# A change to a kernel

A Trainium2 kernel in raw Bass. Each change is traced through the code before it is run; then its result is given, and at the end why.

## The reference

~~~python
import jax, jax.numpy as jnp
from jax import lax
import numpy as np
D_MODEL = 1024
BATCH = 1
SEQ = 512
DEPTH = 2
GRID_W = 64
CTX_LEN = 256
N_MIXERS = 2
N_HEADS = 16
HEAD_DIM = D_MODEL // N_HEADS
WIN_ROWS = 8
WIN_COLS = 16
CONV_WIDTH = 3
MLP_MULT = 4
D_FF = MLP_MULT * D_MODEL
N_CONV_LAYERS = (DEPTH + 1) // 2
N_ATTN_LAYERS = DEPTH // 2
RMS_EPS = 1e-6
NEG_INF = -1e30
ATTN_SCALE = HEAD_DIM ** -0.5
kernel_name = "hybrid_conv_natten_dit_block"
def rmsnorm(x, g):
    xf = x.astype(jnp.float32)
    inv = lax.rsqrt(jnp.mean(xf * xf, axis=-1, keepdims=True) + RMS_EPS)
    return (xf * inv).astype(x.dtype) * g
def ada_terms(cond, w, b):
    m = jax.nn.silu(cond) @ w + b
    return jnp.split(m[..., None, :], 6, axis=-1)
def modulate(h, shift, scale):
    return h * (1.0 + scale) + shift
def squared_relu_mlp(h, w1, w2):
    return jnp.square(jax.nn.relu(h @ w1)) @ w2
def depthwise_conv_centred(u, w):
    pad = CONV_WIDTH // 2
    L = u.shape[1]
    up = jnp.pad(u, ((0, 0), (pad, pad), (0, 0)))
    out = up[:, 0:L] * w[0]
    for j in range(1, CONV_WIDTH):
        out = out + up[:, j:j + L] * w[j]
    return out
def short_conv_mixer(h, w_in, w_conv, w_out):
    b_gate, c_gate, v = jnp.split(h @ w_in, 3, axis=-1)
    return (b_gate * depthwise_conv_centred(c_gate * v, w_conv)) @ w_out
def split_heads(t):
    B, L, _ = t.shape
    return t.reshape(B, L, N_HEADS, HEAD_DIM).transpose(0, 2, 1, 3)
def merge_heads(t):
    B, H, L, dh = t.shape
    return t.transpose(0, 2, 1, 3).reshape(B, L, H * dh)
def dense_ctx_attention(qc, kc, vc):
    s = jnp.einsum('bhqd,bhkd->bhqk', qc, kc).astype(jnp.float32) * ATTN_SCALE
    p = jax.nn.softmax(s, axis=-1).astype(vc.dtype)
    return jnp.einsum('bhqk,bhkd->bhqd', p, vc)
def neighbourhood_latent_attention(q, k, v, kc, vc, rpb):
    B, H, S, dh = q.shape
    rows = S // GRID_W
    kh = min(WIN_ROWS, rows)
    q = q.reshape(B, H, rows, GRID_W, dh) * ATTN_SCALE
    k = k.reshape(B, H, rows, GRID_W, dh)
    v = v.reshape(B, H, rows, GRID_W, dh)
    cols = jnp.arange(GRID_W)
    col_start = jnp.clip(cols - WIN_COLS // 2, 0, GRID_W - WIN_COLS)
    col_mask = (cols[None, :] >= col_start[:, None]) & (cols[None, :] < col_start[:, None] + WIN_COLS)
    dc = jnp.clip(cols[None, :] - cols[:, None] + (WIN_COLS - 1), 0, 2 * WIN_COLS - 2)
    def one_row(r):
        rs = jnp.clip(r - kh // 2, 0, rows - kh)
        q_r = lax.dynamic_index_in_dim(q, r, axis=2, keepdims=False)
        k_rb = lax.dynamic_slice_in_dim(k, rs, kh, axis=2)
        v_rb = lax.dynamic_slice_in_dim(v, rs, kh, axis=2)
        dr = rs + jnp.arange(kh) - r + (WIN_ROWS - 1)
        bias = rpb[:, dr[:, None, None], dc[None, :, :]].transpose(0, 2, 1, 3)
        s_loc = jnp.einsum('bhqd,bhrkd->bhqrk', q_r, k_rb).astype(jnp.float32) + bias.astype(jnp.float32)
        s_loc = jnp.where(col_mask[None, None, :, None, :], s_loc, NEG_INF)
        s_ctx = jnp.einsum('bhqd,bhkd->bhqk', q_r, kc).astype(jnp.float32)
        s_all = jnp.concatenate([s_loc.reshape(B, H, GRID_W, kh * GRID_W), s_ctx], axis=-1)
        p = jax.nn.softmax(s_all, axis=-1).astype(v.dtype)
        p_loc = p[..., :kh * GRID_W].reshape(B, H, GRID_W, kh, GRID_W)
        p_ctx = p[..., kh * GRID_W:]
        return (jnp.einsum('bhqrk,bhrkd->bhqd', p_loc, v_rb)
                + jnp.einsum('bhqk,bhkd->bhqd', p_ctx, vc))
    out = lax.map(one_row, jnp.arange(rows))
    return out.transpose(1, 0, 3, 2, 4).reshape(B, S, H * dh)
def neighbourhood_attention_mixer(h, hc, w_qkv, rpb, w_out, with_ctx_queries):
    D = h.shape[-1]
    q, k, v = [split_heads(t) for t in jnp.split(h @ w_qkv, 3, axis=-1)]
    if with_ctx_queries:
        qc, kc, vc = [split_heads(t) for t in jnp.split(hc @ w_qkv, 3, axis=-1)]
    else:
        kc, vc = [split_heads(t) for t in jnp.split(hc @ w_qkv[:, D:], 2, axis=-1)]
    y = neighbourhood_latent_attention(q, k, v, kc, vc, rpb) @ w_out
    yc = merge_heads(dense_ctx_attention(qc, kc, vc)) @ w_out if with_ctx_queries else None
    return y, yc
def setup_inputs(seed: int = 0) -> dict:
    key = jax.random.key(seed)
    ks = jax.random.split(key, 17)
    D = D_MODEL
    def nrm(k, shape, s):
        return jax.random.normal(k, shape, jnp.float32) * s
    return {
        "x": nrm(ks[0], (BATCH, SEQ, D), 1.0),
        "c": nrm(ks[1], (BATCH, D), 1.0),
        "ctx": nrm(ks[2], (BATCH, CTX_LEN, D), 1.0),
        "c_ctx": nrm(ks[3], (D,), 1.0),
        "norm1_g": 1.0 + nrm(ks[4], (DEPTH, D), 0.02),
        "norm2_g": 1.0 + nrm(ks[5], (DEPTH, D), 0.02),
        "ada_w": nrm(ks[6], (DEPTH, D, 6 * D), D ** -0.5),
        "ada_b": nrm(ks[7], (DEPTH, 6 * D), 0.01),
        "conv_in_w": nrm(ks[8], (N_CONV_LAYERS, D, 3 * D), D ** -0.5),
        "conv_w": nrm(ks[9], (N_CONV_LAYERS, CONV_WIDTH, D), CONV_WIDTH ** -0.5),
        "conv_out_w": nrm(ks[10], (N_CONV_LAYERS, D, D), D ** -0.5),
        "attn_qkv_w": nrm(ks[11], (N_ATTN_LAYERS, D, 3 * D), D ** -0.5),
        "attn_rpb": nrm(ks[12], (N_ATTN_LAYERS, N_HEADS, 2 * WIN_ROWS - 1, 2 * WIN_COLS - 1), 0.1),
        "attn_out_w": nrm(ks[13], (N_ATTN_LAYERS, D, D), D ** -0.5),
        "mlp_w1": nrm(ks[14], (DEPTH, D, D_FF), D ** -0.5),
        "mlp_w2": nrm(ks[15], (DEPTH, D_FF, D), D_FF ** -0.5),
        "final_g": 1.0 + nrm(ks[16], (D,), 0.02),
    }
def reference(x, c, ctx, c_ctx, norm1_g, norm2_g, ada_w, ada_b, conv_in_w, conv_w, conv_out_w,
              attn_qkv_w, attn_rpb, attn_out_w, mlp_w1, mlp_w2, final_g):
    for i in range(DEPTH):
        last = i == DEPTH - 1
        j = i // N_MIXERS
        sh1, sc1, gt1, sh2, sc2, gt2 = ada_terms(c, ada_w[i], ada_b[i])
        csh1, csc1, cgt1, csh2, csc2, cgt2 = ada_terms(c_ctx, ada_w[i], ada_b[i])
        h = modulate(rmsnorm(x, norm1_g[i]), sh1, sc1)
        if i % N_MIXERS == 0:
            y = short_conv_mixer(h, conv_in_w[j], conv_w[j], conv_out_w[j])
            if not last:
                hc = modulate(rmsnorm(ctx, norm1_g[i]), csh1, csc1)
                yc = short_conv_mixer(hc, conv_in_w[j], conv_w[j], conv_out_w[j])
        else:
            hc = modulate(rmsnorm(ctx, norm1_g[i]), csh1, csc1)
            y, yc = neighbourhood_attention_mixer(h, hc, attn_qkv_w[j], attn_rpb[j], attn_out_w[j],
                                                  with_ctx_queries=not last)
        x = x + gt1 * y
        x = x + gt2 * squared_relu_mlp(modulate(rmsnorm(x, norm2_g[i]), sh2, sc2), mlp_w1[i], mlp_w2[i])
        if not last:
            ctx = ctx + cgt1 * yc
            ctx = ctx + cgt2 * squared_relu_mlp(modulate(rmsnorm(ctx, norm2_g[i]), csh2, csc2),
                                                mlp_w1[i], mlp_w2[i])
    return rmsnorm(x, final_g)
_drawn_inputs = setup_inputs
def setup_inputs(seed=0):
    import zlib
    import numpy as np
    out = dict(_drawn_inputs(seed))
    spreads = {}
    factors = {'norm2_g': 3.351, 'attn_rpb': 64.0, 'final_g': 23.506, 'ctx': 64.0, 'c_ctx': 8.0}
    for name, (base, spread) in spreads.items():
        noise = np.random.default_rng([zlib.crc32(name.encode()), seed]).standard_normal(out[name].shape)
        drawn = base * np.exp(spread * noise) if base else spread * noise
        out[name] = __import__('jax').numpy.asarray(drawn.astype(out[name].dtype))
    for name, factor in factors.items():
        out[name] = (out[name] * factor).astype(out[name].dtype)
    return out
~~~

## The kernel

This version passes the check below. Parts that the changes do not touch are left out, as marked.

~~~python
from contextlib import ExitStack
import numpy as np
import concourse.bass as bass
from concourse import mybir
F32 = mybir.dt.float32
F32R = mybir.dt.float32r
ALU = mybir.AluOpType
ACT = mybir.ActivationFunctionType
AX_X = mybir.AxisListType.X
P = 128
D = 1024
KT = D // P
LAT, CTX = 512, 256
TOK = LAT + CTX
ROWS, COLS = 8, 64
# ... lines 16 to 22 left out
ATTN_SCALE = DH ** -0.5
# ... lines 24 to 33 left out
KEY_TILES = [
# ... lines 35 to 42 left out
BPITCH = 47
# ... lines 44 to 56 left out
NCONST = 2 * P + 96
def free(view, dims):
    return bass.AP(view.tensor, view.offset, [list(view.ap[0])] + dims)
def build(nc, x, c, ctx, c_ctx, norm1_g, norm2_g, ada_w, ada_b, conv_in_w, conv_w, conv_out_w,
          attn_qkv_w, attn_rpb, attn_out_w, mlp_w1, mlp_w2, final_g, consts, out):
    base = (nc.sbuf_base + 63) // 64 * 64
    def at(name, shape, dt, word):
        assert base + 4 * (word + int(np.prod(shape[1:]))) <= nc.sbuf_usable_end, name
        return nc.alloc_sbuf_tensor_at(name, shape, dt, offset=base + 4 * word)
# ... lines 66 to 73 left out
    o_acc = o_wl + 4 * KT * P
    o_misc = o_acc + 2 * 2 * 512
    XL = at("x_latent", [P, KT, LAT], F32, o_x)
    XC = at("x_context", [P, KT, CTX], F32, o_x + KT * LAT)
    BT = at("bias_rows", [P, GH, BRUN], F32, o_x + KT * LAT)
    HH = at("h_hi", [P, KT, TOK], F32R, o_h)
    HL = at("h_lo", [P, KT, TOK], F32R, o_h + KT * TOK)
    XN = at("x_rows", [P, TOK // P, D], F32, o_h)
# ... lines 82 to 88 left out
    ADAF = at("ada_first", [P, KT, 2 * D], F32, o_g)
    OH = at("o_hi", [P, KT, LAT], F32R, o_g)
    OL = at("o_lo", [P, KT, LAT], F32R, o_g + KT * LAT)
    QH = at("q_hi", [P, 2, LAT], F32R, o_g + 2 * KT * LAT)
# ... lines 93 to 105 left out
    T1 = at("normed", [P, 2, TOK], F32, o_s)
    HF = at("modulated", [P, 2, TOK], F32, o_s + 2 * TOK)
    AROW = at("ada_first_rows", [2, 4, 512], F32, o_s + 2 * TOK)
    SQ = at("squares", [P, 2, TOK], F32, o_s + 4096)
    SS = at("square_sums", [P, TOK], F32, o_s + 4096 + 2 * TOK)
    WR = at("w_raw", [P, 2, KT, P], F32, o_wr)
    AR = at("ada_raw", [P, 2, 2, 512], F32, o_ar)
# ... lines 113 to 120 stand in the diff
    w += NCONST
    SELR = at("selector", [P, P], F32R, w)
    w += P
    MSKR = at("window_masks", [P, 3, 32], F32R, w)
    w += 96
    ONES = at("ones", [P, P], F32, w)
    w += P
    PT_ = at("params", [P, 176], F32, w)
    w += 176
    ADA = at("ada", [P, 2, 2, 48], F32, w)
    w += 192
    AM = at("scale_terms", [P, 4, 2, KT], F32, w)
    w += 64
    CSI = at("silu_c", [P, KT, 2], F32, w)
    w += 16
# ... lines 136 to 141 stand in the diff
    IDN = CO[:, 0:P]
    scratch = nc.dram_tensor("rpb_scratch", (HEADS, BHEAD), F32).ap()
    bias_rows = nc.dram_tensor("bias_rows_dram", (P, HEADS, BRUN), F32).ap()
    with ExitStack() as es:
        PS = es.enter_context(nc.psum_tensor("ps", [P, 4, 1024], F32))
        PSB = PS[:, :, :].rearrange("p s (b n) -> p (s b) n", b=2)
        def sem(name):
            return es.enter_context(nc.semaphore(name))
        x_in = [sem(f"x_in{t}") for t in range(TOK // P)]
        pa_in, pb_in, const_in, rpb_in, scratch_in = map(sem, ("pa_in", "pb_in", "const_in", "rpb_in", "scratch_in"))
        af_in = [sem(f"ada_first_in{k}") for k in range(KT)]
        w_in = [sem(f"w_in{s}") for s in range(2)]
        a_in = [sem(f"ada_in{s}") for s in range(2)]
        rows_in, bias_in, out_done = map(sem, ("rows_in", "bias_in", "out_done"))
        ones_set, rpb_zero, rpb_rev, par_t, sel_set, silu_e, silu_d, silu_r, silu_done, af_mm, af_rows = map(sem, (
            "ones_set", "rpb_zero", "rpb_rev", "par_t", "sel_set", "silu_e", "silu_d", "silu_r", "silu_done",
            "ada_first_mm", "ada_first_rows"))
        hi_done, lo_done, units_done, act_evac, dve_evac = map(sem, (
# ... lines 160 to 168 stand in the diff
            "s_mm", "m_ctx", "m_all", "m_neg", "e_done", "r_done", "p_done", "pt_mm", "pt_hi", "pt_done",
            "o_mm", "o_hi", "o_done"))
        y_out, yt_mm, row_done = map(sem, ("y_out", "yt_mm", "row_done"))
        block = es.enter_context(nc.Block())
        def norm_count(n):
            return 2 * min(n, 3) + max(n - 3, 0)
        SEG = {TOK: [(0, LAT), (LAT, TOK)], LAT: [(0, LAT)]}
# ... lines 176 to 183 left out
            if phase == "attn_out":
                return a, d + s
            return a + i * KT + min(max(s, 0), KT), d + i * KT + min(s, 0) + max(s - KT, 0)
# ... lines 187 to 198 stand in the diff
                           (16, norm2_g.rearrange("l (k p) -> (l k) p", p=P)),
                           (32, final_g.rearrange("(k p) -> k p", p=P))):
                sp.dma_start(PRA[r:r + src.shape[0], :], src).then_inc(pa_in, 16)
# ... lines 202 to 205 left out
            for k in range(0, KT, 2):
                sp.dma_start(ADAF[:, k, :], ada_w[0, k * P:(k + 1) * P, 0:2 * D]).then_inc(af_in[k], 16)
# ... lines 208 to 212 left out
            with sp.Fori(1, 3) as i1:
                i = i1 - 1
                for s in range(12):
                    col = (D, 2 * D, 0)[s % 3]
# ... lines 217 to 220 left out
            def mlp(layer, phase):
                w1 = mlp_w1[layer].rearrange("(k p) n -> p k n", p=P)
                w2 = mlp_w2[layer].rearrange("(k p) n -> p k n", p=P)
                with sp.Fori(0, CHUNKS) as i:
                    for s in range(KT):
                        load(phase, i, s, w1[:, :, bass.ds(i * D + s * P, P)])
# ... lines 227 to 231 left out
            with sp.Fori(0, 2) as i:
                for gg in range(2):
                    for s in range(6):
                        load("attn", i, 6 * gg + s, qkv[:, :, bass.ds(i * 4 * P + (2 * gg + s % 2) * P + (s // 2) * D, P)])
                    sp.wait_ge(h_done, 3 * KT)
# ... lines 237 to 248 left out
        def _(pool):
            pool.memset(ONES[:, :], 1.0).then_inc(ones_set, 1)
            pool.memset(EPSC[:, :], EPS).then_inc(ones_set, 1)
# ... lines 252 to 284 left out
        def _(pe):
            def unit_mms(slot, wslots, hi, lo, tok, ready=None):
                segs = SEG[tok]
                for k in range(KT):
                    for p_ in range(3):
# ... lines 290 to 292 left out
                        for sl, ws in zip(slot, wslots):
                            for a, b in segs:
                                mm = pe.matmul(PS[:, sl, a:b], wt[:, ws, k, :], rt[:, k, a:b],
                                               start=(k == 0 and p_ == 0), stop=(k == KT - 1 and p_ == 2))
                            if k == KT - 1 and p_ == 2:
                                mm.then_inc(units_done, 1)
# ... lines 299 to 305 left out
            def reduce_ada(i, b, slot):
                pe.wait_ge(ada_used, (i * 4 + b + 1) * 4 + 2)
                for cond in range(2):
                    for n in range(4):
                        mm = pe.matmul(PS[:, slot, TOK + cond * 4 + n:TOK + cond * 4 + n + 1],
                                       AC[:, b % 2, cond, n * P:(n + 1) * P], ONES[:, 0:1], start=True, stop=True)
                mm.then_inc(ada_red, 4)
            def turn_ada(i, b, n, slot):
                if n == 0:
                    pe.wait_ge(ada_used, (i * 3 + 8 + b + 1) * 4 + 2)
                for cond in range(2):
                    mm = pe.transpose(PS[:, slot, TOK + cond * P:TOK + (cond + 1) * P],
                                      AC[:, b % 2, cond, n * P:(n + 1) * P], IDN)
# ... lines 319 to 329 stand in the diff
            pe.wait_ge(pb_in, 16)
            pe.transpose(PS[:, 3, 512:512 + 96], PRB[:, :], CO[0:96, 0:96]).then_inc(par_t, 1)
            for k in range(KT):
# ... lines 333 to 336 left out
                for t in range(TOK // P):
                    if k == 0:
                        pe.wait_ge(x_in[t], 16)
                    mm = pe.transpose(PS[:, k % 4, t * P:(t + 1) * P], XN[:, t, k * P:(k + 1) * P], IDN)
                mm.then_inc(units_done, 1)
# ... lines 342 to 344 left out
            for k in range(KT):
                pe.wait_ge(af_in[k], 16)
                for n in range(4):
                    mm = pe.matmul(PSB[0:2, n, :], CSI[:, k, :], ADAF[:, k, n * 512:(n + 1) * 512],
                                   start=(k == 0), stop=(k == KT - 1), skip_group_check=True)
                    if k == KT - 1:
# ... lines 351 to 356 stand in the diff
                mm = pe.transpose(PS[:, 2, 2 * n:2 * n + 2], AROW[:, n // 4, n % 4 * P:(n % 4 + 1) * P], CO[0:2, 0:2])
                if n % 8 == 7:
                    mm.then_inc(ada_red, 3)
            with pe.Fori(0, 2) as i:
                for s in range(12):
                    if s == 1:
                        continue
                    if s in RED_CONV:
                        wait_slot("conv_in", i, s)
                        reduce_ada(i, RED_CONV[s], s % 4)
                    if s == 0:
                        wait_unit("conv_in", i, 1)
                        wait_slot("conv_in", i, 1)
                        unit_mms([0, 1], [0, 1], HH, HL, TOK, (h_hi, h_done, 0))
# ... lines 371 to 373 left out
                        unit_mms([s % 4], [s % 4], HH, HL, TOK)
            for s in range(KT):
                wait_unit("conv_out", 0, s)
# ... lines 377 to 382 stand in the diff
                        if s == 1:
                            continue
                        if layer == 0 and s in RED_MLP:
                            wait_slot(phase, i, s)
                            turn_ada(i, *RED_MLP[s], s % 4)
                        if s == 0:
                            wait_unit(phase, i, 1)
                            wait_slot(phase, i, 1)
                            unit_mms([0, 1], [0, 1], HH, HL, tok, (h_hi, h_done, norm_no * KT))
                        else:
                            wait_unit(phase, i, s)
                            wait_slot(phase, i, s)
                            if s < KT:
                                unit_mms([s % 4], [s % 4], HH, HL, tok)
                            elif s == KT:
                                unit_mms([s % 4], [s % 4], GH_, GL_, tok,
                                         (g_hi, g_done, KT + layer * CHUNKS * KT + i * KT))
                            else:
# ... lines 401 to 406 stand in the diff
                loc = ROWS * wide
                if n >= 2:
                    pe.wait_ge(e_done, 16 * i + 8 * gg + n - 1)
                for hh in range(2):
                    bank = PSB[:, 2 * (n % 2) + hh, :]
                    rows = slice(64 * hh, 64 * hh + 64)
                    pe.matmul(bank[:, 0:loc], SELR[rows, :],
                              free(MSKR[rows, MASK_OF[j], 0:wide], [[1, wide], [0, ROWS]]),
                              start=True, stop=False, skip_group_check=True)
                    for p_, (qt, kt) in enumerate(((QH, KH), (QH, KL), (QL, KH))):
                        q = qt[rows, pp, P * j:P * (j + 1)]
                        at_ = 0
                        for a, b in KEYS[j]:
                            pe.matmul(bank[:, at_:at_ + b - a], q, kt[rows, pp, a:b], start=False, stop=False,
                                      skip_group_check=True)
                            at_ += b - a
                        mm = pe.matmul(bank[:, loc:loc + CTX], q, kt[rows, pp, LAT:TOK],
                                       start=False, stop=(p_ == 2), skip_group_check=True)
                mm.then_inc(s_mm, 1)
            def transposes(i, gg, n):
# ... lines 427 to 431 left out
                for t in range(4):
                    for hh in range(2):
                        e = EE[:, n % 2, hh, :]
                        first = KEY_TILES[j][t][3] if t < 2 else ROWS * wide + (t - 2) * P
                        src = e[:, first:first + P]
                        mm = pe.transpose(PS[:, 2, (2 * t + hh) * P:(2 * t + hh + 1) * P], src, IDN)
                mm.then_inc(pt_mm, 1)
            def values(i, gg, n):
# ... lines 440 to 444 left out
                for t, (vt, r0, r1) in enumerate(tiles):
                    for p_, (a, b) in enumerate(((VH, PTH), (VH, PTL), (VL, PTH))):
                        mm = pe.matmul(PSB[:, 6 + n % 2, 0:2 * P], a[r0:r1, vt, pp * P:(pp + 1) * P], b[r0:r1, t, :],
                                       start=(t == 0 and p_ == 0), stop=(t == 3 and p_ == 2), skip_group_check=True)
                mm.then_inc(o_mm, 1)
            pe.wait_ge(sel_set, 2)
            with pe.Fori(0, 2) as i:
                for gg in range(2):
                    for s in range(4):
# ... lines 454 to 461 left out
                        unit_mms([s], [(6 * gg + s) % 4], HH, HL, LAT if s < 2 else TOK,
                                 (h_hi, h_done, 2 * KT) if s == 0 else None)
                    wait_unit("attn", i, 6 * gg + 5)
                    a = (6 * gg + 4) % 4
                    for t in range(6):
# ... lines 467 to 470 left out
                        for k in range(KT):
                            for p_, (ht, wt) in enumerate(((HH, WH), (HL, WH), (HH, WL))):
                                mm = pe.matmul(PSB[:, t // 2, (t % 2) * 256:(t % 2) * 256 + 256], ht[:, k, t * P:(t + 1) * P],
                                               wt[:, a:a + 2, k, :], start=(k == 0 and p_ == 0),
                                               stop=(k == KT - 1 and p_ == 2), skip_group_check=True)
                        if t % 2:
                            mm.then_inc(v_mm, 1)
# ... lines 478 to 488 left out
            for s in range(KT):
# ... lines 490 to 493 left out
                    pe.wait_ge(o_done, 32 + 1)
                else:
# ... lines 496 to 503 stand in the diff
                    pe.wait_ge(row_done, k - 1)
                for t in range(LAT // P):
                    mm = pe.transpose(PS[:, k % 2, t * P:(t + 1) * P], HF[:, k % 2, t * P:(t + 1) * P], IDN)
                mm.then_inc(yt_mm, 1)
        @block.scalar
        def _(act):
# ... lines 510 to 516 left out
            for k in range(1, KT, 2):
                act.dma_start(ADAF[:, k, :], ada_w[0, k * P:(k + 1) * P, 0:2 * D]).then_inc(af_in[k], 16)
# ... lines 519 to 528 left out
            def squares(n, k, wait, tok):
                act.wait_ge(*wait)
                if k >= 3:
                    act.wait_ge(ss_done, 6 * n + k - 2)
                dst = SS if k == 0 else SQ[:, k % 2, :]
                ins = act.activation(dst[:, 0:LAT], XL[:, k, :], ACT.Square)
# ... lines 535 to 544 stand in the diff
                    act.wait_ge(t1_done, n * KT + k + 1)
                    if ada is None:
                        if k >= 2:
                            act.wait_ge(yt_mm, k - 1)
                        act.activation(HF[:, k % 2, 0:LAT], T1[:, k % 2, 0:LAT], ACT.Copy,
                                       scale=PT_[:, 32 + k:33 + k]).then_inc(y_out, 1)
                        continue
                    layer, sh = ada
                    if k >= 2:
                        act.wait_ge(h_done, n * KT + k - 1)
                    for cond, (a, b) in enumerate(SEG[tok]):
# ... lines 556 to 565 stand in the diff
            act.wait_ge(par_t, 2)
            act.activation(PT_[:, 80:176], PS[:, 3, 512:608], ACT.Copy).then_inc(act_evac, 1)
            act.wait_ge(act_evac, 2)
            act.activation(CT[:, 0, :], PT_[:, 64:80], ACT.Exp, scale=-1.0).then_inc(silu_e, 1)
            act.wait_ge(const_in, 16)
            act.activation(SELR[:, :], CO[:, P:2 * P], ACT.Copy).then_inc(sel_set, 1)
            act.activation(MSKR[:, :, :], CO[:, 2 * P:].rearrange("p (m c) -> p m c", m=3), ACT.Copy).then_inc(sel_set, 1)
            for k in range(KT):
# ... lines 574 to 579 stand in the diff
            norm(0, TOK, (0, 0))
            with act.Fori(0, 2) as i:
                for s in range(12):
                    split_ahead("conv_in", i, s)
                    t = s // 3
                    if s % 3 == 0:
                        act.wait_ge(units_done, PRO + 12 * i + s + 1)
                        act.activation(CS_[:, t % 2, :], PS[:, s % 4, 0:TOK], ACT.Copy).then_inc(act_evac, 1)
                    elif s % 3 == 1:
                        act.wait_ge(dve_evac, PRO + 8 * i + 2 * t + 1)
                        act.activation(YY[:, t % 2, 0:TOK + 1], UU[:, t % 2, 0:TOK + 1], ACT.Copy,
                                       scale=PT_[:, bass.ds(i * 4 + 40 + t, 1)]).then_inc(y_done, 1)
                    else:
                        act.wait_ge(dve_evac, PRO + 8 * i + 2 * t + 2)
                        act.activation(GH_[:, bass.ds(i * 4 + t, 1), :].rearrange("p a n -> p (a n)"),
                                       GF[:, t % 2, :], ACT.Copy).then_inc(g_hi, 1)
# ... lines 596 to 601 stand in the diff
                def chunk(i, last):
                    for s in range(2 * KT):
                        if not (last and layer == 1 and s >= 2 * KT - 2):
                            split_ahead(phase, i, s)
                        if s < KT:
                            act.wait_ge(units_done, unit_index(phase, i, s) + PRO + 1)
                            act.wait_ge(a_done, i * KT + layer * CHUNKS * KT + s + 1)
                            if layer == 0 and s in RED_MLP:
                                tile = i * 12 + 4 * RED_MLP[s][0] + RED_MLP[s][1]
                                for cond in range(2):
                                    act.activation(JUNK[:, cond, :], PS[:, s % 4, TOK + cond * P:TOK + (cond + 1) * P],
                                                   ACT.Copy, accum_out=ADA[:, 1, cond, bass.ds(tile, 1)])\
                                        .then_inc(ada_set, 1)
                            act.activation(RR[:, s % 2, 0:tok], PS[:, s % 4, 0:tok], ACT.Relu).then_inc(act_evac, 1)
                            act.wait_ge(act_evac, evac_counts(phase, i, s + 1)[0])
                            act.activation(GH_[:, s, 0:tok], RR[:, s % 2, 0:tok], ACT.Square).then_inc(g_hi, 1)
                        elif last:
                            squares(norm_next, s - KT, (dve_evac, evac_counts(phase, i, s + 1)[1]), tok)
                with act.Fori(0, CHUNKS - 1) as i:
# ... lines 621 to 626 stand in the diff
                    def exps(n):
                        keys = ROWS * WIDTH[n % 4] + CTX
                        act.wait_ge(m_neg, 16 * i + 8 * gg + n + 2)
                        for hh in range(2):
                            ins = act.activation(EE[:, n % 2, hh, 0:keys], PSB[:, 2 * (n % 2) + hh, 0:keys], ACT.Exp,
                                                 bias=SM[:, n % 2, 2, hh:hh + 1], accum_out=SM[:, n % 2, 3, hh:hh + 1])
                        ins.then_inc(e_done, 1)
                    for s in range(4):
                        split_ahead("attn", i, 6 * gg + s)
                        act.wait_ge(units_done, PRO + U_ATTN + 12 * i + 6 * gg + s + 1)
                        if s < 2:
                            for a, b, to in Q_ORDER:
                                ins = act.activation(QH[:, s, to:to + b - a], PS[:, s, a:b], ACT.Copy, scale=ATTN_SCALE)
                            ins.then_inc(qk_hi, 1)
                        else:
                            act.activation(KH[:, s - 2, :], PS[:, s, 0:TOK], ACT.Copy).then_inc(qk_hi, 1)
# ... lines 643 to 650 left out
                    for n in range(8):
                        pp, j = n // 4, n % 4
                        act.wait_ge(pt_mm, 16 * i + 8 * gg + n + 1)
                        act.activation(PTH[:, :, :].rearrange("p t n -> p (t n)"), PS[:, 2, :], ACT.Copy).then_inc(pt_hi, 1)
# ... lines 655 to 657 left out
                        for hh in range(2):
                            rows = slice(64 * hh, 64 * hh + 64)
                            dst = OH[rows, bass.ds(i * 4 + 2 * gg + pp, 1), P * j:P * (j + 1)]
                            ins = act.activation(dst.rearrange("p a n -> p (a n)"),
                                                 PSB[rows, 6 + n % 2, hh * P:(hh + 1) * P], ACT.Copy)
                        ins.then_inc(o_hi, 1)
# ... lines 664 to 671 stand in the diff
            def split_lo(u, slot):
                dve.wait_ge(hi_done, u + 1)
                dve.tensor_tensor(WL[:, slot, :, :], WR[:, slot % 2, :, :], WH[:, slot, :, :].bitcast(F32),
# ... lines 675 to 677 left out
            def sums(n, k, tok):
                if k == 0 or k == KT - 1:
                    return
                dve.wait_ge(sq_done, n * KT + k + 1)
                if k >= 2:
                    dve.wait_ge(ss_done, 6 * n + k - 1)
# ... lines 684 to 707 stand in the diff
                    if ada is None:
                        if k + 1 < KT:
                            t1(k + 1)
                        dve.wait_ge(yt_mm, k + 1)
# ... lines 712 to 721 stand in the diff
                dve.wait_ge(ada_set, count)
                for cond in range(2):
                    dve.scalar_tensor_tensor(AM[:, n, cond, :], ADA[:, layer, cond, sc:sc + KT], 1.0,
                                             PT_[:, gcol:gcol + KT], ALU.add, ALU.mult).then_inc(am_set, 1)
            def ada_entry(layer, entry, half, slot, b, q, buf, blocks_reduced):
# ... lines 727 to 729 left out
                for kk in range(2):
                    for cond in range(2):
                        sc = CSI[:, 2 * q + kk, cond:cond + 1]
                        a = AC[:, buf, cond, :]
                        first = q == 0 and kk == 0
                        if kk:
                            dve.wait_ge(ada_step, entry * 3 + cond + 1)
                        elif not first:
                            dve.wait_ge(*((ada_used, entry + 2) if cond else (ada_step, entry * 3)))
                        if first:
                            ins = dve.tensor_scalar(a, AR[:, slot, kk, :], sc, None, ALU.mult)
                        else:
                            ins = dve.scalar_tensor_tensor(a, AR[:, slot, kk, :], sc, a, ALU.mult, ALU.add)
                        ins.then_inc(ada_used if kk and cond else ada_step, 1)
            def ada_out(slot, tile):
                for cond in range(2):
                    dve.tensor_tensor(ADA[:, 0, cond, bass.ds(tile, 4)], PS[:, slot, TOK + 4 * cond:TOK + 4 * cond + 4],
                                      PT_[:, bass.ds(tile + 80, 4)], ALU.add).then_inc(ada_set, 1)
            def residual(slot, k, layer, gate, tok, by_column=False):
                y, xk = PS[:, slot, 0:LAT], XL[:, k, :]
# ... lines 750 to 752 left out
                ins = dve.scalar_tensor_tensor(xk, y, ADA[:, layer, 0, gate + k:gate + k + 1], xk, ALU.mult, ALU.add)
                if tok > LAT:
                    ins = dve.scalar_tensor_tensor(XC[:, k, :], PS[:, slot, LAT:TOK],
                                                   ADA[:, layer, 1, gate + k:gate + k + 1], XC[:, k, :], ALU.mult, ALU.add)
                ins.then_inc(dve_evac, 1)
            for what in (lo_done, lo_done, ada_used, ada_used, a_done, a_done, m_neg, r_done, pt_done, o_done):
                dve.engine_nop().then_inc(what, 1)
            for k in range(KT):
                dve.wait_ge(units_done, k + 1)
                dve.tensor_copy(XL[:, k, :], PS[:, k % 4, 0:LAT])
                dve.tensor_copy(XC[:, k, :], PS[:, k % 4, LAT:TOK]).then_inc(dve_evac, 1)
                if k == 1:
                    dve.wait_ge(silu_e, 1)
                    dve.tensor_scalar(CT[:, 1, :], CT[:, 0, :], 1.0, None, ALU.add).then_inc(silu_d, 1)
                    dve.wait_ge(silu_d, 1)
                    dve.reciprocal(CT[:, 2, :], CT[:, 1, :]).then_inc(silu_r, 1)
                    dve.wait_ge(silu_r, 1)
                    dve.tensor_tensor(CSI[:, :, :], PT_[:, 64:80].rearrange("p (a k) -> p k a", a=2),
                                      CT[:, 2, :].rearrange("p (a k) -> p k a", a=2), ALU.mult).then_inc(silu_done, 1)
                if k == 3:
                    dve.wait_ge(rpb_zero, 1)
                    dve.wait_ge(rpb_in, 16)
                    dve.tensor_copy(free(RPB[:, 711:712], [[-BPITCH, 15], [-1, 31]]), RPN[:, :, :]).then_inc(rpb_rev, 1)
# ... lines 776 to 780 left out
            def first_ada():
                dve.wait_ge(ada_red, 6)
                for cond in range(2):
                    dve.tensor_tensor(ADA[:, 0, cond, 0:16], free(PS[:, 2, cond:cond + 1], [[2, 16]]), PT_[:, 80:96],
                                      ALU.add).then_inc(ada_set, 1)
# ... lines 786 to 788 left out
            dve.wait_ge(h_done, KT)
            for col in (0, LAT + 1, TOK + 2):
                dve.memset(UU[:, :, col:col + 1], 0.0)
            with dve.Fori(0, 2) as i:
                n = 0
                for s in range(12):
# ... lines 795 to 803 left out
                    if s % 3 == 1:
# ... lines 805 to 808 left out
                        dve.tensor_tensor(UU[:, t % 2, LAT + 2:TOK + 2], PS[:, s % 4, LAT:TOK], CS_[:, t % 2, LAT:TOK],
                                          ALU.mult).then_inc(dve_evac, 1)
                    elif s % 3 == 2:
                        y = YY[:, t % 2, 0:TOK + 1]
                        dve.wait_ge(y_done, 4 * i + t + 1)
                        for tap in (1, 2):
                            dve.scalar_tensor_tensor(y, UU[:, t % 2, tap:tap + TOK + 1],
                                                     PT_[:, bass.ds(i * 4 + 40 + KT * tap + t, 1)], y,
                                                     ALU.mult, ALU.add).then_inc(y_mid, 1)
                            dve.wait_ge(y_mid, 8 * i + 2 * t + tap)
                        dve.tensor_tensor(GF[:, t % 2, 0:LAT], PS[:, s % 4, 0:LAT], YY[:, t % 2, 0:LAT], ALU.mult)
                        dve.tensor_tensor(GF[:, t % 2, LAT:TOK], PS[:, s % 4, LAT:TOK], YY[:, t % 2, LAT + 1:TOK + 1],
                                          ALU.mult).then_inc(dve_evac, 1)
# ... lines 822 to 834 left out
            def mlp(layer, phase, tok, norm_next):
                tiles = layer * CHUNKS * KT
                def chunk(i, last):
                    n = 0
                    for s in range(2 * KT):
                        if not (last and layer == 1 and s >= 2 * KT - 2):
                            split_ahead(phase, i, s)
                        if layer == 0:
# ... lines 843 to 846 left out
                        if s < KT:
                            dve.wait_ge(act_evac, evac_counts(phase, i, s + 1)[0])
                            dve.wait_ge(g_done, i * KT + KT + tiles + s - 1)
                            r = RR[:, s % 2, 0:tok]
                            dve.tensor_tensor(AA[:, s % 2, 0:tok], r, r, ALU.mult).then_inc(a_done, 1)
                            dve.wait_ge(a_done, i * KT + 2 + tiles + s + 1)
                            dve.wait_ge(g_hi, i * KT + KT + tiles + s + 1)
                            dve.tensor_tensor(GL_[:, s, 0:tok], AA[:, s % 2, 0:tok], GH_[:, s, 0:tok].bitcast(F32),
                                              ALU.subtract).then_inc(g_done, 1)
                        else:
                            dve.wait_ge(units_done, unit_index(phase, i, s) + PRO + 1)
                            if layer == 0 and s in RED_MLP:
                                tile = i * 12 + 4 * RED_MLP[s][0] + RED_MLP[s][1]
                                dve.reduce_sum(ADA[:, 1, :, bass.ds(tile, 1)],
                                               PS[:, s % 4, TOK:].rearrange("p (c m) -> p c m", c=2),
                                               AX_X).then_inc(ada_set, 1)
                            residual(s % 4, s - KT, layer, 40, tok)
                            if last and s > KT:
                                sums(norm_next, s - KT - 1, tok)
                with dve.Fori(0, CHUNKS - 1) as i:
                    chunk(i, False)
# ... lines 868 to 878 stand in the diff
                    def maxima(n):
                        wide = WIDTH[n % 4]
                        loc = ROWS * wide
# ... lines 882 to 886 left out
                        for hh in range(2):
                            s_loc = PSB[:, b0 + hh, 0:loc].rearrange("p (c r) -> p c r", r=ROWS)
                            last = BRUN - 1 - (8 if n % 4 == 0 else 0)
                            bias = free(BT[:, 2 * (n // 4) + hh, last:last + 1], [[-1, wide], [-BPITCH, ROWS]])
                            dve.tensor_tensor_reduce(s_loc, s_loc, bias, 1.0, LOWEST, ALU.add,
# ... lines 892 to 894 left out
                        dve.scalar_tensor_tensor(SM[:, n % 2, 2, :], SM[:, n % 2, 1, :], -1.0, SM[:, n % 2, 0, :],
                                                 ALU.mult, ALU.min).then_inc(m_neg, 1)
                    def recip(n):
                        dve.wait_ge(e_done, 16 * i + 8 * gg + n + 1)
                        dve.reciprocal(SM[:, n % 2, 4, :], SM[:, n % 2, 3, :]).then_inc(r_done, 1)
                    for s in range(4):
                        split_ahead("attn", i, 6 * gg + s)
                        dve.wait_ge(qk_hi, 8 * i + 4 * gg + s + 1)
                        if s < 2:
                            for a, b, to in Q_ORDER:
                                ins = dve.scalar_tensor_tensor(
                                    QL[:, s, to:to + b - a], PS[:, s, a:b], ATTN_SCALE,
                                    QH[:, s, to:to + b - a].bitcast(F32), ALU.mult, ALU.subtract)
                            ins.then_inc(qkv_done, 1)
                        else:
                            dve.tensor_tensor(KL[:, s - 2, :], PS[:, s, 0:TOK], KH[:, s - 2, :].bitcast(F32),
# ... lines 911 to 921 left out
                    for n in range(8):
# ... lines 923 to 932 left out
                        for hh in range(2):
# ... lines 934 to 937 left out
                            ins = dve.tensor_tensor(lo, PSB[rows, 6 + n % 2, hh * P:(hh + 1) * P], hi, ALU.subtract)
                        ins.then_inc(o_done, 1)
# ... lines 940 to 952 left out
def kernel(**inputs):
# ... lines 954 to 959 left out
    for name in _INS:
        a = _np.ascontiguousarray(inputs[name])
        arrays[f"in_{name}_dram"] = a
        args.append(nc.dram_tensor(f"in_{name}_dram", a.shape, _mybir.dt.from_np(a.dtype), kind="ExternalInput").ap())
    arrays["consts_dram"] = constants()
    args.append(nc.dram_tensor("consts_dram", (P, NCONST), _mybir.dt.float32, kind="ExternalInput").ap())
    for i, (shape, dtype) in enumerate(_OUTS):
        dt = _mybir.dt.from_np(_np.dtype(dtype))
        args.append(nc.dram_tensor(f"out_{i}_dram", shape, dt, kind="ExternalOutput").ap())
# ... lines 969 to 971 left out
~~~

## The check

Each version is built for the chip and then run in the instruction-level simulator with its race detector on. The run must end, and the outputs must be finite and agree with the reference within bounds. A version can fail by a data race, a semaphore race, a deadlock, NaN or inf, wrong values, a read of memory that it has not written, or a refusal by the build. The simulator fills memory that was never written with NaN and refuses most reads of bytes that still belong to an earlier tile.

## Change 1, to the kernel above

~~~diff
--- before.py
+++ after.py
@@ -113,8 +113,7 @@
     WH = at("w_hi", [P, 4, KT, P], F32R, o_wh)
     WL = at("w_lo", [P, 4, KT, P], F32R, o_wl)
     AC = at("ada_acc", [P, 2, 2, 512], F32, o_acc)
-    SD = at("rms", [P, TOK], F32, o_acc)
-    INV = at("inv_rms", [P, TOK], F32, o_acc + TOK)
+    DI = at("inv_diag", [P, TOK // P, P], F32, o_acc)
     EE = at("probs", [P, 2, 2, 512], F32, o_acc)
     w = o_misc
     CO = at("consts", [P, NCONST], F32, w)
@@ -136,6 +135,8 @@
     CT = at("silu_tmp", [P, 3, 16], F32, w)
     w += 48
     JUNK = at("unused_copy", [P, 2, P], F32, o_s + 4 * TOK)
+    RMS = at("rms", [P, 2, 8], F32, w)
+    w += 16
     EPSC = at("epsilon", [P, 1], F32, w)
     w += 8
     SM = at("softmax_small", [P, 2, 5, 2], F32, w)
@@ -160,9 +161,9 @@
             "hi_done", "lo_done", "units_done", "act_evac", "dve_evac"))
         ada_used, ada_red, ada_step, ada_set, am_set = map(sem, (
             "ada_used", "ada_red", "ada_step", "ada_set", "am_set"))
-        sq_done, ss_done, ms_done, sd_done, inv_done = map(sem, (
-            "sq_done", "ss_done", "ms_done", "sd_done", "inv_done"))
-        t1_done, hf_done, h_hi, h_done = map(sem, ("t1_done", "hf_done", "h_hi", "h_done"))
+        sq_done, ss_done, ms_done, rms_done, rec_done, diag_done, inv_done = map(sem, (
+            "sq_done", "ss_done", "ms_done", "rms_done", "rec_done", "diag_done", "inv_done"))
+        t1_done, hf_lat, hf_ctx, h_hi, h_done = map(sem, ("t1_done", "hf_lat", "hf_ctx", "h_hi", "h_done"))
         y_done, y_mid, g_hi, g_done, a_done = map(sem, ("y_done", "y_mid", "g_hi", "g_done", "a_done"))
         qk_hi, v_mm, v_hi, qkv_done = map(sem, ("qk_hi", "v_mm", "v_hi", "qkv_done"))
         s_mm, m_ctx, m_all, m_neg, e_done, r_done, p_done, pt_mm, pt_hi, pt_done, o_mm, o_hi, o_done = map(sem, (
@@ -187,12 +188,14 @@
         def unit_index(phase, i, s):
             return {"conv_in": U_CONV_IN + i * 12, "conv_out": U_CONV_OUT, "mlp0": U_MLP[0] + i * 16,
                     "attn": U_ATTN + i * 12, "attn_out": U_ATTN_OUT, "mlp1": U_MLP[1] + i * 16}[phase] + s
-        ADA_CONV = [[(s // 2, 2 * (s % 2) + n) for n in range(2)] for s in range(6)] + \
-                   [[(3, s)] for s in range(4)] + [[], []]
-        RED_CONV = {4: 0, 5: 1, 7: 2, 11: 3}
+        ADA_CONV = [[] for _ in range(12)]
+        for b_, first in enumerate((0, 2, 5, 8)):
+            for q_ in range(4):
+                ADA_CONV[first + q_ // 2].append((b_, q_))
+        RED_CONV = {5: 0, 7: 1, 8: 2, 11: 3}
         ADA_MLP = [[(0, 0), (0, 1)], [(0, 2), (0, 3)]] + [[(1, s)] for s in range(4)] + \
                   [[(2, s)] for s in range(4)] + [[] for _ in range(6)]
-        RED_MLP = {3 + t: (t // 4, t % 4) for t in range(12)}
+        RED_MLP = {4 + t: (t // 4, t % 4) for t in range(12)}
         @block.sync
         def _(sp):
             for r, src in ((0, norm1_g.rearrange("l (k p) -> (l k) p", p=P)),
@@ -319,11 +322,20 @@
                 mm.then_inc(ada_red, 1)
             def norm(n, tok):
                 pe.wait_ge(ss_done, 6 * (n + 1))
-                for a, b in SEG[tok]:
-                    pe.matmul(PS[:, 3, a:b], ONES[:, :], SS[:, a:b], start=True, stop=False)
-                pe.wait_ge(sq_done, KT * (n + 1))
-                for a, b in SEG[tok]:
-                    pe.matmul(PS[:, 3, a:b], ONES[:, :], SQ[:, 1, a:b], start=False, stop=True).then_inc(ms_done, 1)
+                for sq in (SS, SQ[:, 1, :]):
+                    if sq is not SS:
+                        pe.wait_ge(sq_done, KT * (n + 1))
+                    for g, (a, b) in enumerate(SEG[tok]):
+                        for t in range(a // P, b // P):
+                            mm = pe.matmul(PS[:, 2, g * 512 + t:g * 512 + t + 1], sq[:, t * P:(t + 1) * P], ONES[:, 0:1],
+                                           start=(sq is SS and t == a // P), stop=(sq is not SS), skip_group_check=True)
+                        if sq is not SS:
+                            mm.then_inc(ms_done, 1)
+            def norm_inverse(n, tok):
+                for g, (a, b) in enumerate(SEG[tok]):
+                    pe.wait_ge(diag_done, norm_count(n) + g + 1)
+                    pe.matmul(PS[:, 3, a:b], ONES[:, :], DI[:, a // P:b // P, :], start=True, stop=True)\
+                        .then_inc(inv_done, 1)
             pe.wait_ge(const_in, 16)
             pe.wait_ge(pa_in, 96)
             pe.transpose(PS[:, 3, 0:80], PRA[:, :], CO[0:80, 0:80]).then_inc(par_t, 1)
@@ -351,6 +363,8 @@
                         mm.then_inc(af_mm, 1)
                 if k == 3:
                     norm(0, TOK)
+                if k == 5:
+                    norm_inverse(0, TOK)
             for n in range(16):
                 if n % 8 == 0:
                     pe.wait_ge(af_rows, n // 8 + 1)
@@ -377,6 +391,7 @@
                 wait_slot("conv_out", 0, s)
                 unit_mms([s % 4], [s % 4], GH_, GL_, TOK, (g_hi, g_done, 0) if s == 0 else None)
             norm(1, TOK)
+            norm_inverse(1, TOK)
             def mlp(layer, phase, tok, norm_no):
                 with pe.Fori(0, CHUNKS) as i:
                     for s in range(2 * KT):
@@ -401,6 +416,7 @@
                                 unit_mms([s % 4], [s % 4], GH_, GL_, tok)
             mlp(0, "mlp0", TOK, 1)
             norm(2, TOK)
+            norm_inverse(2, TOK)
             def scores(i, gg, n):
                 pp, j = n // 4, n % 4
                 wide = WIDTH[j]
@@ -496,8 +512,10 @@
                     wait_slot("attn_out", 0, s)
                 unit_mms([s % 4], [s % 4], OH, OL, LAT)
             norm(3, LAT)
+            norm_inverse(3, LAT)
             mlp(1, "mlp1", LAT, 3)
             norm(4, LAT)
+            norm_inverse(4, LAT)
             for k in range(KT):
                 pe.wait_ge(y_out, k + 1)
                 if k >= 2:
@@ -535,10 +553,12 @@
                 if tok > LAT:
                     ins = act.activation(dst[:, LAT:TOK], XC[:, k, :], ACT.Square)
                 ins.then_inc(sq_done, 1)
-            def norm(n, tok, ada):
+            def root(n, tok):
                 for g, (a, b) in enumerate(SEG[tok]):
                     act.wait_ge(ms_done, norm_count(n) + g + 1)
-                    act.activation(SD[:, a:b], PS[:, 3, a:b], ACT.Sqrt, bias=EPSC[:, 0:1], scale=1.0 / D).then_inc(sd_done, 1)
+                    act.activation(RMS[:, 0, a // P:b // P], PS[:, 2, g * 512 + a // P:g * 512 + b // P], ACT.Sqrt,
+                                   bias=EPSC[:, 0:1], scale=1.0 / D).then_inc(rms_done, 1)
+            def norm(n, tok, ada):
                 if ada is not None:
                     act.wait_ge(am_set, 2 * (n + 1))
                 for k in range(KT):
@@ -556,10 +576,8 @@
                         ins = act.activation(HH[:, k, a:b], T1[:, k % 2, a:b], ACT.Identity,
                                              bias=ADA[:, layer, cond, sh + k:sh + k + 1], scale=AM[:, n, cond, k:k + 1])
                     ins.then_inc(h_hi, 1)
-                    for cond, (a, b) in enumerate(SEG[tok]):
-                        ins = act.activation(HF[:, k % 2, a:b], T1[:, k % 2, a:b], ACT.Identity,
-                                             bias=ADA[:, layer, cond, sh + k:sh + k + 1], scale=AM[:, n, cond, k:k + 1])
-                    ins.then_inc(hf_done, 1)
+                    act.activation(HF[:, k % 2, 0:LAT], T1[:, k % 2, 0:LAT], ACT.Identity,
+                                   bias=ADA[:, layer, 0, sh + k:sh + k + 1], scale=AM[:, n, 0, k:k + 1]).then_inc(hf_lat, 1)
             act.wait_ge(ones_set, 2)
             act.wait_ge(par_t, 1)
             act.activation(PT_[:, 0:80], PS[:, 3, 0:80], ACT.Copy).then_inc(act_evac, 1)
@@ -574,6 +592,7 @@
                 squares(0, k, (dve_evac, k + 1), TOK)
             split_hi((0, 0), 0)
             split_hi((1, 0), 1)
+            root(0, TOK)
             for n in range(2):
                 act.wait_ge(af_mm, 2 * n + 2)
                 act.activation(AROW[:, 2 * n:2 * n + 2, :], PSB[0:2, 2 * n:2 * n + 2, :], ACT.Copy).then_inc(af_rows, 1)
@@ -596,6 +615,7 @@
             for s in range(KT):
                 split_ahead("conv_out", 0, s)
                 squares(1, s, (dve_evac, PRO + 2 * KT + s + 1), TOK)
+            root(1, TOK)
             norm(1, TOK, (0, 24))
             def mlp(layer, phase, tok, norm_next):
                 tiles = KT + layer * CHUNKS * KT
@@ -621,6 +641,7 @@
                     chunk(i, False)
                 chunk(CHUNKS - 1, True)
             mlp(0, "mlp0", TOK, 2)
+            root(2, TOK)
             norm(2, TOK, (1, 0))
             with act.Fori(0, 2) as i:
                 for gg in range(2):
@@ -664,8 +685,10 @@
             for s in range(KT):
                 split_ahead("attn_out", 0, s)
                 squares(3, s, (dve_evac, PRO + (3 + CHUNKS) * KT + s + 1), LAT)
+            root(3, LAT)
             norm(3, LAT, (1, 24))
             mlp(1, "mlp1", LAT, 4)
+            root(4, LAT)
             norm(4, LAT, None)
         @block.vector
         def _(dve):
@@ -684,24 +707,31 @@
                 dve.tensor_tensor(SS[:, 0:tok], SS[:, 0:tok], SQ[:, k % 2, 0:tok], ALU.add).then_inc(ss_done, 1)
             def norm(n, tok, ada, meanwhile=None):
                 for g, (a, b) in enumerate(SEG[tok]):
-                    dve.wait_ge(sd_done, norm_count(n) + g + 1)
-                    dve.reciprocal(INV[:, a:b], SD[:, a:b]).then_inc(inv_done, 1)
+                    t0, t1_ = a // P, b // P
+                    dve.wait_ge(rms_done, norm_count(n) + g + 1)
+                    dve.reciprocal(RMS[:, 1, t0:t1_], RMS[:, 0, t0:t1_]).then_inc(rec_done, 1)
+                    dve.wait_ge(rec_done, norm_count(n) + g + 1)
+                    dve.tensor_tensor(DI[:, t0:t1_, :], free(IDN, [[0, t1_ - t0], [1, P]]),
+                                      free(RMS[:, 1, t0:t1_], [[1, t1_ - t0], [0, P]]), ALU.mult).then_inc(diag_done, 1)
                 if meanwhile:
                     meanwhile()
-                dve.wait_ge(inv_done, norm_count(n) + len(SEG[tok]))
                 def t1(k):
                     if ada is None and k >= 2:
                         dve.wait_ge(y_out, k - 1)
                     elif k >= 2:
-                        dve.wait_ge(hf_done, n * KT + k - 1)
+                        dve.wait_ge(hf_lat, n * KT + k - 1)
+                    if k == 0:
+                        dve.wait_ge(inv_done, norm_count(n) + 1)
                     if n == 2:
                         for a, dims in ((0, [[COLS - 8, 2], [1, 8], [COLS, ROWS]]), (8, [[1, COLS - 16], [COLS, ROWS]])):
                             ins = dve.tensor_tensor(T1[:, k % 2, a * WIN:a * WIN + ROWS * (16 if a == 0 else COLS - 16)],
-                                                    free(XL[:, k, a:a + 1], dims), free(INV[:, a:a + 1], dims), ALU.mult)
+                                                    free(XL[:, k, a:a + 1], dims), free(PS[:, 3, a:a + 1], dims), ALU.mult)
                     else:
-                        ins = dve.tensor_tensor(T1[:, k % 2, 0:LAT], XL[:, k, :], INV[:, 0:LAT], ALU.mult)
+                        ins = dve.tensor_tensor(T1[:, k % 2, 0:LAT], XL[:, k, :], PS[:, 3, 0:LAT], ALU.mult)
                     if tok > LAT:
-                        ins = dve.tensor_tensor(T1[:, k % 2, LAT:TOK], XC[:, k, :], INV[:, LAT:TOK], ALU.mult)
+                        if k == 0:
+                            dve.wait_ge(inv_done, norm_count(n) + 2)
+                        ins = dve.tensor_tensor(T1[:, k % 2, LAT:TOK], XC[:, k, :], PS[:, 3, LAT:TOK], ALU.mult)
                     ins.then_inc(t1_done, 1)
                 t1(0)
                 for k in range(KT):
@@ -712,10 +742,17 @@
                         dve.tensor_copy(OUTB[:, k, :, :].rearrange("p t n -> p (t n)"), PS[:, k % 2, 0:LAT])\
                             .then_inc(row_done, 1)
                         continue
+                    layer, sh = ada
+                    if tok > LAT:
+                        dve.wait_ge(t1_done, n * KT + k + 1)
+                        dve.tensor_scalar(HF[:, k % 2, LAT:TOK], T1[:, k % 2, LAT:TOK], AM[:, n, 1, k:k + 1],
+                                          ADA[:, layer, 1, sh + k:sh + k + 1], ALU.mult, ALU.add).then_inc(hf_ctx, 1)
                     if k + 1 < KT:
                         t1(k + 1)
+                    if tok > LAT:
+                        dve.wait_ge(hf_ctx, n * KT + k + 1)
                     dve.wait_ge(h_hi, n * KT + k + 1)
-                    dve.wait_ge(hf_done, n * KT + k + 1)
+                    dve.wait_ge(hf_lat, n * KT + k + 1)
                     dve.tensor_tensor(HL[:, k, 0:tok], HF[:, k % 2, 0:tok], HH[:, k, 0:tok].bitcast(F32),
                                       ALU.subtract).then_inc(h_done, 1)
             def scale_terms(n, layer, gcol, sc, count):
@@ -868,11 +905,11 @@
                 chunk(CHUNKS - 1, True)
                 sums(norm_next, KT - 1, tok)
             mlp(0, "mlp0", TOK, 2)
-            dve.wait_ge(ada_set, 18 + 48 + 20)
+            dve.wait_ge(ada_set, 18 + 48 + 16)
             dve.tensor_tensor(ADA[:, 1, :, :], ADA[:, 1, :, :], free(PT_[:, 128:129], [[0, 2], [1, 48]]),
                               ALU.add).then_inc(ada_set, 1)
-            scale_terms(2, 1, KT, 8, 18 + 49 + 20)
-            scale_terms(3, 1, 3 * KT, 32, 18 + 49 + 20)
+            scale_terms(2, 1, KT, 8, 18 + 49 + 16)
+            scale_terms(3, 1, 3 * KT, 32, 18 + 49 + 16)
             norm(2, TOK, (1, 0))
             with dve.Fori(0, 2) as i:
                 for gg in range(2):
~~~

### Trace

1. The hunks, in order.
   - SD and INV go; DI (768 words) takes their place at `o_acc`, sharing it with AC and EE.
   - RMS adds 16 words after CT.
   - sd_done and hf_done go; rms_done, rec_done, diag_done, hf_lat and hf_ctx arrive, and inv_done moves to PE.
   - ADA_CONV, RED_CONV and RED_MLP are rescheduled.
   - PE `norm` writes single columns of PS slot 2 (banks 4, 5); `norm_inverse` writes slot 3 (banks 6, 7), at k==3 and k==5 of the first-ada loop and after each later norm.
   - ACT gets `root`, and its `norm` writes only the latent half of HF.
   - DVE `norm` does the reciprocal, DI, T1 from PSUM, and the context half of HF.
   - The ada_set constants change from 20 to 16.

2. Arithmetic of the norm. `PS[:, 2, g * 512 + t:...]` receives `sq[:, t*P:(t+1)*P]` transposed times a ones column, so partition m holds the sum for token 128t+m. Are the flags right? In bank 4, t=0 has start=True. By the Trainium skill's PSUM page that clears the written bits of the whole bank, so t=1..3, without start, overwrite. The SQ pass then adds to all four. Bank 5 does the same from t=4. The start on t=0 comes before any other column of the bank is written, so it cancels no partial sum.

3. DI is identity times `free(RMS[:, 1, t0:t1_], [[1, n],[0, P]])`, diagonal by block. ONES.T @ DI[:, 0:4, :] gives column 128t+j = inv of that token on every partition, 512 columns in bank 6; the second group puts 256 in bank 7. Each output stays in one bank. The T1 multiply has one PSUM and one SBUF input, which is legal for VectorE. For n=2 the `free` dims on `PS[:, 3, a:a+1]` index the same token columns that INV had.

4. Counts. ms_done, rms_done, rec_done, diag_done and inv_done each rise once per group, which `norm_count` matches: 2, 2, 2, 1, 1. hf_ctx rises only in norms 0..2, where n*KT+k+1 is exact. hf_lat rises KT times in norms 0..3, and norm 4 takes the `ada is None` path on y_out.

5. Is slot 2 free when PE `norm` begins on ss_done 6(n+1)? The sixth sum is k=6. It waits sq_done for k=6, whose square waits dve_evac of unit 6 or 14, both slot 2; for n=0 it is transpose k=6, slot 2. So the slot has been drained. Slot 3 is written only after diag_done, hence after sq_done KT(n+1), whose last square follows the evacuation of slot 3. Closed.

6. Prologue. The first-ada matmuls use `PSB[0:2, n, :]`, banks 0..3, so they are apart from 4..7. The later transposes write `PS[:, 2, 2n:2n+2]` over the sums in bank 4. Has ACT read them? `norm_inverse(0)` at k==5 waited diag_done 2, which follows rms_done 2. Could PE stall for ever at k==5? DVE issues both diagonals before `meanwhile()`, and ACT runs `root(0)` before its AROW copies, needing only PE's ms_done from k==3. There is no cycle.

7. How long does slot 3 hold inv? DVE reads it until t1(7). The first unit after each norm goes to slots 0 and 1 (attn: 0) and carries `ready` on h_done. The lines of that per-k wait are left out, but the k=7 data is HL, written after t1(7) on DVE. Unit 3 follows on PE, whose matmuls the Trainium skill says start and complete in order. Norm 4 is followed only by transposes into slots 0 and 1. Within a norm, DVE reads bank 6 after its own increment while PE fills bank 7; different banks do not collide.

8. HF context on DVE. `dve.wait_ge(t1_done, n*KT+k+1)` covers the read of T1, then hf_ctx n*KT+k+1 is waited before HL reads HF. AM and ADA scalars come from earlier DVE instructions, with the t1_done wait of a later one between. T1 slot reuse: ACT's last read of k-2 is HF latent, covered by hf_lat n*KT+k-1; DVE's own context read of k-2 is covered by its wait on hf_ctx n*KT+k-1. AROW shares bytes with HF at o_s+2*TOK. The context write follows `first_ada`, which waits ada_red 6 for all AROW transposes (its call is in left-out lines, but ADA for norm 0 comes from it).

9. DI over AC and EE. DVE writes DI after rms_done, which follows ms_done on PE, thus after every earlier reduce, turn and EE transpose. The next AC write follows the inv_done waits in t1(0); the next EE write on ACT follows t1_done. CO is read by DVE after ACT and PE ordering that begins with const_in. Closed.

10. ada_set. Per mlp0 chunk, RED_MLP now spans s=4..15: s=4..7 add 2 each (8), s=8..15 add 1 each (8), so 16 and 64 over four chunks. 18+64 = 18+48+16; the bias add makes 18+49+16. Both agree.

11. MLP schedule, buffer `b % 2`. Block 2's first entry at DVE s=6 reuses buffer 0, read by block 0's turns at s=4..7. Can PE reach the s=7 turn without DVE passing 6? It needs unit 6 finished and slot 3 evacuated by ACT from unit 3. Two units are split in the prologue, which indicates unit 6's split at s=4. ACT's s=3 relu needs a_done of an earlier s. So yes. Next chunk's block 0 needs turns at s=12..15; the s=15 turn needs only unit 11 evacuated. The s=15 turn's `reduce_sum` precedes the residual's dve_evac on DVE.

12. Conv schedule. Blocks enter at s=0,1; 2,3; 5,6; 8,9 and reduce at s=5,7,8,11. None of those is s%3==0, so each has a DVE evacuation. DVE s=5 (buffer 0) needs PE's reduce at 5, whose slot 1 was drained at s=1. DVE s=8 needs the reduce at 7, slot 3 drained by ACT from s=3. PE at 8 needs entries finished at DVE s=6; at 11, s=9. No cycle. The Pool loads and `ada_entry` waits are left out; the (b,q) order is unchanged and the density is at most two per step, as before.

13. Legality. `tensor_scalar` takes two fp32 [P,1] scalars, which may share an instruction. RMS costs 64 bytes a partition. No printed line still names SD, INV or hf_done.

14. Forecast: the riskiest new access is DVE's long PSUM read of slot 3 against later unit matmuls. It is closed by h_done on the first unit and PE's in-order matmuls. The residual doubt lies in left-out schedule lines. A pass is expected.

Verdict before the run: it passes the check (chance of passing: 86 in 100).

### Result

The version passed the check.

## Why change 1 passed

A near version gave wrong values:

~~~text
output 0 (1, 512, 1024): relative error 2.124e+00 (under 2e-2 is asked for); farthest at (0, 99, 694): -672.9486694335938 for -67.60708618164062
~~~

From that version to this one:

~~~diff
--- before.py
+++ after.py
@@ -329,5 +329,5 @@
                         for t in range(a // P, b // P):
                             mm = pe.matmul(PS[:, 2, g * 512 + t:g * 512 + t + 1], sq[:, t * P:(t + 1) * P], ONES[:, 0:1],
-                                           start=(sq is SS), stop=(sq is not SS), skip_group_check=True)
+                                           start=(sq is SS and t == a // P), stop=(sq is not SS), skip_group_check=True)
                         if sq is not SS:
                             mm.then_inc(ms_done, 1)
~~~

The likeliest break was PE `norm`: up to four single-column sums share one 2 KiB bank of slot 2 and stay open across two passes, `SS` and then `SQ[:, 1, :]`. The deciding rule is on the PSUM skill page: a matmul with the first flag clears the written bits of its whole bank over the quadrants it writes, and a later matmul without the flag overwrites where the bit is clear.

`start=(sq is SS and t == a // P)` sends that flag once per bank, at t=0 and t=4, before the bank's other columns are written. The other columns then overwrite and set their bits, and the second pass adds to all.

The near version had `start=(sq is SS)`. Each column cleared its predecessors' bits, so in the second pass t=0, 1, 2 and t=4 were overwritten with the k=7 squares alone; only t=3 and t=5 accumulated. Too small a sum gives too large an inverse. The message fits: token 99 lies in t=0, and -672.95 against -67.61 is about ten times too large. One norm would give roughly the square root of 8, so compounding over the norms is likely (not run separately). `skip_group_check=True` stands in both versions.

On a chip. No chip run of this version is shown, and a pass in the simulator leaves that open.

The trace in hindsight. Step 2 decided it: it found the one clear per bank and the order that makes it harmless, exactly where the near version differs. One false step. Step 11 says "the s=15 turn needs only unit 11 evacuated"; in PE's queue that turn also stands behind the matmuls of units 12 to 14. Its conclusion survives, because DVE's s=15 residual waits for unit 15, which PE issues after the turn. Recounts hold: ada_set 18 + 4 × 16 = 18 + 48 + 16, and six `ss_done` per norm from k=1 to 6. Steps 7, 8, 11 and 12 leaned on left-out lines; step 11 inferred that weights are split two units ahead. The pass settles those doubts for the simulator only.

To carry over. When several accumulation columns in one PSUM bank stay open across passes, check that the start flag is set only on the first matmul issued in that bank and quadrant, since each start clears the bank's written bits for the other columns.
